# A change to a kernel

A Trainium2 kernel in raw Bass. Each change is traced through the code before it is run; then its result is given, and at the end why.

## The inputs

From the reference program:

~~~python
D_MODEL = 1024
BATCH = 1
SEQ = 512
DEPTH = 1
CHUNK = 64
N_MIXERS = 3
N_LAYERS_A = len(range(0, DEPTH, N_MIXERS))
N_LAYERS_B = len(range(1, DEPTH, N_MIXERS))
N_LAYERS_C = len(range(2, DEPTH, N_MIXERS))
RMS_EPS = 1e-6
D_FF = 4 * D_MODEL
CONV_W = 4
GDN_DK = 128
GDN_DV = 128
GDN_HEADS = D_MODEL // GDN_DK
GDN_QK = GDN_HEADS * GDN_DK
GDN_V = GDN_HEADS * GDN_DV
GDN_CONV_CH = 2 * GDN_QK + GDN_V
GDN_IN = GDN_CONV_CH + GDN_V + 2 * GDN_HEADS
S5_GROUP = 16
S5_GROUPS = D_MODEL // S5_GROUP
S5_STATE = 64
M2_INNER = 2 * D_MODEL
M2_HEAD_DIM = 64
M2_HEADS = M2_INNER // M2_HEAD_DIM
M2_GROUPS = 8
M2_HPG = M2_HEADS // M2_GROUPS
M2_STATE = 128
M2_BC = M2_GROUPS * M2_STATE
M2_CONV_CH = M2_INNER + 2 * M2_BC
M2_IN = M2_INNER + M2_CONV_CH + M2_HEADS
HEAD_DIM = 64
CONV_HEADS = 4
ATTN_HEADS = 8
SGU_HEADS = 4
CONV_W_2 = CONV_HEADS * HEAD_DIM
ATTN_W = ATTN_HEADS * HEAD_DIM
SGU_W = SGU_HEADS * HEAD_DIM
D_MIX = CONV_W_2 + ATTN_W + SGU_W
CONV_WIDTH = 3
def setup_inputs(seed=0):
    out = dict(first_inputs(seed))
    for name, value in second_inputs(seed + 1).items():
        if name != "x":
            out[name + "_2"] = value
    return out
def setup_inputs(seed=0):
    import zlib
    import numpy as np
    out = dict(_drawn_inputs(seed))
    spreads = {}
    factors = {'norm_mlp_g': 2.73,
     'gdn_o_norm_g': 3.709,
     'q_norm_g_2': 5.472,
     'k_norm_g_2': 7.43,
     'sgu_norm_g_2': 6.456,
     'sgu_b_2': 4.743,
     'norm3_g_2': 35.703}
    for name, (base, spread) in spreads.items():
        noise = np.random.default_rng([zlib.crc32(name.encode()), seed]).standard_normal(out[name].shape)
        drawn = base * np.exp(spread * noise) if base else spread * noise
        out[name] = __import__('jax').numpy.asarray(drawn.astype(out[name].dtype))
    for name, factor in factors.items():
        out[name] = (out[name] * factor).astype(out[name].dtype)
    return out
~~~

## The kernel

This version passes the check below. Parts that the changes do not touch are left out, as marked.

~~~python
from contextlib import ExitStack
import numpy as np
import concourse.bass as bass
from concourse import mybir
ACT = mybir.ActivationFunctionType
ALU = mybir.AluOpType
F32 = mybir.dt.float32
F32R = mybir.dt.float32r
P = 128
T = 512
D = 1024
KT = D // P
H = 8
C = T // P
EPS = 1e-6
LEVELS = 7
FF_GROUPS = 4
PAIRS = 4
TAPS = 4
HD = 64
TAPS2 = 3
LN_EXP = "natural_log_exp_and_others"
NEG = -1e30
U_OUT1 = 4 * H
U_FF1 = U_OUT1 + KT
U_PLE = U_FF1 + 16 * FF_GROUPS
# ... lines 27 to 29 left out
U_FF2 = U_OUT2 + KT
U_GATE = U_FF2 + 16 * FF_GROUPS
U_END = U_GATE + KT
PC = {}
# ... lines 34 to 40 left out
ZAT = ((0, 0, 0), (1, 0, T), (2, 0, 2 * T), (1, 3 * P, T + 3 * P))
ZBANK = ((0, T), (T, T), (2 * T, 2 * P))
ZW = 2 * T + 2 * P
CST = 1024
class Unit:
    def __init__(self, const, reg=0, per=0):
        if isinstance(reg, int):
            const, reg, per = const + reg * per, 0, 0
        assert per % 4 == 0
        self.const, self.reg, self.per = const, reg, per
    def plus(self, n):
        return Unit(self.const + n, self.reg, self.per)
    def number(self, n=0):
        return self.const + n if self.per == 0 else self.reg * self.per + (self.const + n)
    def half(self, n=0):
        return self.const // 2 + n if self.per == 0 else self.reg * (self.per // 2) + (self.const // 2 + n)
    def known_below(self, n):
        return self.per == 0 and self.const < n
def build(nc, a, out):
    ctx = ExitStack()
    with ctx:
        def sb(name, shape, dt=F32):
            return ctx.enter_context(nc.sbuf_tensor(name, shape, dt))
        def bank(name):
            return ctx.enter_context(nc.psum_tensor(name, [P, T], F32))
        def sem(name):
            return ctx.enter_context(nc.semaphore(name))
        h = sb("h", [P, KT, T])
        xh, xl = sb("xh", [P, KT, T], F32R), sb("xl", [P, KT, T], F32R)
        yh, yl = sb("yh", [P, KT, T], F32R), sb("yl", [P, KT, T], F32R)
        raw = [sb(f"raw{n}", [P, D]) for n in range(2)]
        wh = [sb(f"wh{n}", [P, D], F32R) for n in range(4)]
        wl = [sb(f"wl{n}", [P, D], F32R) for n in range(4)]
        cst = sb("cst", [P, CST])
# ... lines 75 to 83 stand in the diff
        def ch(ap, c):
            return ap[:, c * P:(c + 1) * P]
        def c3(ap):
            return ap.rearrange("p (c t) -> p c t", c=C)
        def ch5(ap, n):
            return ap[:, n * T:(n + 1) * T]
# ... lines 90 to 103 left out
        def over_chunks(m):
            return m.unsqueeze(1).broadcast_to([P, C, P])
        def halves(ap, n, second):
            return ap.rearrange("p (g two s) -> p g two s", two=2, s=1 << n)[:, :, second, :]
# ... lines 108 to 115 stand in the diff
        graw, gs, grow, brow = W(7), W(8), W(9), W(10)
        decs, Lts, qkd = [W(11), M(0)], [W(12), W(15)], W(13)
        Tts, TT0, Xe = [W(16)[:, 0:P], W(16)[:, P:2 * P]], W(16)[:, 2 * P:3 * P], W(16)[:, 3 * P:3 * P + HD]
        TT, Xl, kb, kd, vb = W(17), W(18)[:, 0:C * HD], W(19), W(20), W(21)
        nw, qd, vn, egs, osq, yb = W(22), W(23), W(24), [W(25), M(1)], W(26), W(27)
        ktoks, ksq = [M(2), M(3)], M(4)
        S = W(28)[:, 0:P]
# ... lines 123 to 129 left out
        acc = [bank(f"acc{n}") for n in range(2)]
        ps = [bank(f"ps{n}") for n in range(6)]
        proj = nc.dram_tensor("proj", (P, KT, T), F32, kind="Internal").ap()
        rows = nc.dram_tensor("rows", (2, C, H, P), F32, kind="Internal").ap()
        s_par, s_x, s_cst, s_wab = sem("params_in"), [sem(f"x_in{n}") for n in range(4)], sem("const_in"), sem("wab_in")
        w_in = [sem(f"weights_in{n}") for n in range(2)]
        hi_done, lo_done, unit_done = sem("hi_done"), sem("lo_done"), sem("unit_done")
        evac = [sem(f"acc_evacuated{n}") for n in range(2)]
        sqs, accs_t, rs_mm, lnd, rst = sem("squares"), sem("sq_sums"), sem("rstd_mm"), sem("ln_done"), sem("rstd_ready")
        xh_done, xl_done = sem("xh_done"), sem("xl_done")
        g_act, g_dve, g_pe, g_dma = sem("gate_act"), sem("gate_dve"), sem("gate_pe"), sem("gate_rows_out")
        rows_in, conv_st = sem("rows_in"), sem("conv_steps")
        bsk_d, kbkd_d, t_zero, t64_d = sem("v_scale"), sem("kb_kd_done"), sem("t_zeroed"), sem("t_halves")
        k_silu, q_silu, v_silu, g_silu = sem("k_silu"), sem("q_silu"), sem("v_silu"), sem("gate_silu")
# ... lines 144 to 152 stand in the diff
        w_d, nw_d, v_d, vn_d, su_d, s_d, o_d = (sem("w_done"), sem("nw_done"), sem("v_done"), sem("vn_done"),
                                                sem("state_mm"), sem("s_done"), sem("o_done"))
        osq_d, oss_d, oln, ors, o1_d, yb_d, yh_d, yl_d = (sem("o_squared"), sem("o_sums"), sem("o_ln"), sem("o_rstd"),
                                                   sem("o_scaled"), sem("y_done"), sem("yh_done"), sem("yl_done"))
# ... lines 157 to 162 left out
        y_free = sem("yh_read")
# ... lines 164 to 214 left out
        def u_v(j):
            return u_q(j).plus(1)
        def u_g(j):
            return u_q(j).plus(2)
        def conv_at(sec, j):
            if sec == 1:
# ... lines 221 to 226 stand in the diff
            return (u_q, u_k, u_v)[sec](j)
        block = ctx.enter_context(nc.Block())
        def exists(u):
            return u.per != 0 or u.const < U_END
        def load_unit(sp, n, b):
            if not isinstance(n, int) or n >= 2:
                sp.wait_ge(lo_done, n - 1)
            sp.dma_start(raw[b][:].unsqueeze(1), a["weights"][:, bass.ds(n, 1), :]).then_inc(w_in[b], 16)
        def load_units(sp, first, last):
            with sp.Fori(first // 2, last // 2) as n:
                for b in range(2):
                    load_unit(sp, n * 2 + b, b)
        def slot(u):
            if u.per == 0 and u.const == U_OUT1 + 4:
                return xh[:, 6:8, :].rearrange("p k t -> p (k t)"), xl[:, 6:8, :].rearrange("p k t -> p (k t)")
            return wh[u.const % 4], wl[u.const % 4]
        def slot_free(u):
            return u.number({U_OUT1 + 4: -4, U_OUT1 + 8: -7}.get(u.const, -3) if u.per == 0 else -3)
        def split_hi(act, u):
            act.wait_ge(w_in[u.const % 2], u.half(1) * 16)
            if not u.known_below(4):
                act.wait_ge(unit_done, slot_free(u))
            nc.scalar.activation(slot(u)[0][:], raw[u.const % 2][:], ACT.Copy).then_inc(hi_done, 1)
        def split_lo(dve, u):
            dve.wait_ge(hi_done, u.number(1))
            if not u.known_below(4):
                dve.wait_ge(unit_done, slot_free(u))
            hi, lo = slot(u)
            nc.vector.tensor_tensor(lo[:], raw[u.const % 2][:], hi[:].bitcast(F32), ALU.subtract).then_inc(lo_done, 1)
# ... lines 256 to 259 left out
        def unit_steps(pe, u, mh, ml, gate=None, order=range(KT), freed=None):
# ... lines 261 to 277 left out
        def run_unit(pe, u, mh, ml, gate=None, order=range(KT), freed=None):
            for _ in unit_steps(pe, u, mh, ml, gate, order, freed):
                pass
        @block.sync
        def _(sp):
            sp.dma_start(par[:, 0:NPAR], a["params"]).then_inc(s_par, 16)
            load_unit(sp, 0, 0)
            for n in range(4):
                sp.dma_start(h[:, 2 * n:2 * n + 2, :],
                             a["xT"].rearrange("(k p) t -> p k t", p=P)[:, 2 * n:2 * n + 2, :]).then_inc(s_x[n], 16)
                if n == 1:
                    sp.dma_start(keep[:], a["keep"]).then_inc(s_keep, 16)
            sp.dma_start(W(21)[:, 0:2 * P], a["w_ab"]).then_inc(s_wab, 16)
            load_unit(sp, 1, 1)
            sp.dma_start(cst[:, 0:5 * 16], a["levels"]).then_inc(s_cst, 16)
            load_units(sp, 2, U_OUT1 + 4)
            sp.wait_ge(xsg_d, 3 * H + 1)
            sp.dma_start(cst[:], a["cst2"]).then_inc(s_cst, 16)
            load_units(sp, U_OUT1 + 4, U_FF1)
            sp.wait_ge(o_d, H)
# ... lines 298 to 307 stand in the diff
            sp.wait_ge(out_d, 16 * KT)
        def pe_gate_steps(pe):
            def mm():
# ... lines 311 to 481 left out
                def step():
                    tx_group(pe, i, r, True, early)
                    if r == 1 and past:
                        pe_norm(pe, b - 1)
# ... lines 486 to 519 left out
                def step():
                    pe.wait_ge(vn_d, b * 4 + c + 1)
                    if c == 0 and past:
                        pe.wait_ge(oln, b)
                        pe.wait_ge(o1_d, b)
                    if c < C - 1:
                        nc.tensor.matmul(ps[4][:, 0:P], ch(kd, c), ch(vn, c), start=True, stop=True).then_inc(su_d, 1)
                    last = nc.tensor.matmul(ch(ps[5], c), ch(vn, c), ch(qkd, c), start=(c == 0), stop=True)
                    if c == C - 1:
                        last.then_inc(o_d, 1)
# ... lines 530 to 607 left out
        def pe_gdn(pe):
            def units(i):
# ... lines 610 to 621 left out
            todo = units(H - 1)
            pe_period(pe, H - 1, SHORT_FILL, pe_head_steps(pe, H - 1), todo)
            for _ in todo:
                pass
# ... lines 626 to 650 stand in the diff
        accb, rstd = W(27), W(28)
        yl_done = sem("hidden_split")
        hid_sq, hid_h = sem("hidden_squared"), sem("hidden_hi")
        def pe_pair_steps(pe, i):
            b = i - 1
            past = not isinstance(i, int) or i > 1
            def vtok():
                u = Unit(U_ATT - 4 + 2, i, 4)
                pe.wait_ge(evac[u.const % 2], u.half(1))
# ... lines 660 to 682 left out
                def step():
                    pe.wait_ge(ew_d, (b * 2 + n + 1) * 3)
                    for kb in (0, 1, 3, 2):
                        for qb in range(kb, C):
                            at = ZAT[C - 1 - qb][2] + kb * P
                            last = nc.tensor.transpose(zps(n, kb, ZAT[kb][1] + (qb - kb) * P, P), rz[n][:, at:at + P], ident)
                        if kb != 1:
                            last.then_inc(tr_d, 1)
# ... lines 691 to 712 left out
        def pe_proj(pe, n):
            u = U_PLE + n
            pe.wait_ge(lo_done, u + 1)
            if n == 0:
                pe.wait_ge(p_lo, 1)
            else:
                pe.wait_ge(evac[(u - 1) % 2], (u - 1) // 2 + 1)
            for m in range(4):
                for k in range(2):
                    hi, lo = ch(wh[u % 4], k * 4 + m), ch(wl[u % 4], k * 4 + m)
                    nc.tensor.matmul(ps[2 + m][:], hi, ph[:, k, :], start=(k == 0), stop=False)
                    nc.tensor.matmul(ps[2 + m][:], hi, pl[:, k, :], start=False, stop=False)
                    mm = nc.tensor.matmul(ps[2 + m][:], lo, ph[:, k, :], start=False, stop=(k == 1))
                mm.then_inc(unit_done if m == 3 else ple_mm, 1)
        ATT_FILL = [0, 14, 7, 4, 7]
        QK_AT = (22, 26)
        def pe_att(pe, i, head, project):
            normed = not (isinstance(i, int) and i == PAIRS)
            if not head:
                pe.wait_ge(s_cst, 32)
                def gate(k):
                    pe.wait_ge(xl_done, 2 * KT + k + 1)
# ... lines 735 to 793 left out
        def pe_final(pe):
            for n in range(KT):
                def gate(k):
                    pe.wait_ge(xl_done, 4 * KT + k + 1)
                run_unit(pe, Unit(U_GATE + n), xh, xl, gate if n == 0 else None)
# ... lines 799 to 801 left out
        def _(pe):
# ... lines 803 to 812 stand in the diff
                pe_att(pe, i, True, True)
# ... lines 814 to 816 left out
            firsts = [unit_steps(pe, Unit(U_OUT2 + n), yh, yl, mixed_gate, order) for n in range(2)]
            for unit in firsts:
                for _ in range(4):
                    next(unit)
            for unit in firsts:
                for _ in unit:
# ... lines 823 to 831 stand in the diff
            nc.scalar.activation(dst, src, ACT.Ln, scale=scale, bias=EPS).then_inc(lnd, 1)
            act.wait_ge(lnd, n)
            nc.scalar.activation(dst, dst, ACT.Exp, scale=-0.5).then_inc(rst, 1)
        def act_gate_steps(act):
            def s1():
# ... lines 837 to 839 left out
                nc.scalar.activation(small[:, 64:96], small[:, 64:96], ACT.Exp, scale=-1.0).then_inc(g_act, 1)
# ... lines 841 to 1079 left out
        def act_norm_tile(act, m, b, half, gname):
            n = act_nrm[0]
            act_nrm[0] += 1
            act.wait_ge(evac[b], half)
            nc.scalar.activation(xh[:, m, :], h[:, m, :], ACT.Copy, scale=pc(gname, m)).then_inc(xh_done, 1)
            if n > KT:
                act.wait_ge(accs_t, n - KT)
            nc.scalar.activation(W(26), h[:, m, :], ACT.Square).then_inc(sqs, 1)
            if gname == "fn_g":
# ... lines 1089 to 1118 stand in the diff
            act.wait_ge(ln_sem, n)
            nc.scalar.activation(buf, buf, ACT.Exp, scale=-0.5).then_inc(rs_sem, 1)
        def act_proj(act, n):
            u = U_PLE + n
            split_hi(act, Unit(u + 2))
# ... lines 1124 to 1248 left out
        def _(act):
# ... lines 1250 to 1257 left out
            for k in range(KT):
                nc.scalar.activation(W(11 + k), h[:, k, :], ACT.Square).then_inc(sqs, 1)
# ... lines 1260 to 1264 left out
            for n in range(KT):
                u = Unit(U_OUT1 + n)
# ... lines 1267 to 1276 stand in the diff
                act_att(act, i, True, True)
            act_att(act, PAIRS, True, True)
            act_conv_sgu(act)
            for n in range(KT):
# ... lines 1281 to 1290 stand in the diff
                dve.wait_ge(g_pe, 1)
                nc.vector.tensor_tensor(W(22), ps[1][:], xrstd, ALU.mult).then_inc(g_dve, 1)
            def s2a():
                dve.wait_ge(g_pe, 2)
                src = ps[2][:, 0:64].rearrange("p (c x h) -> p x c h", x=2, c=C)
                dtb = par[:, PC["dt_b"][0]:PC["dt_b"][1]].unsqueeze(1).broadcast_to([P, C, H])
                nc.vector.tensor_tensor(small[:, 0:32].rearrange("p (c h) -> p c h", c=C), src[:, 0], dtb,
                                        ALU.add).then_inc(g_dve, 1)
                nc.vector.tensor_copy(small[:, 32:64].rearrange("p (c h) -> p c h", c=C), src[:, 1]).then_inc(g_dve, 1)
# ... lines 1300 to 1604 left out
        def dve_stream_tile(dve, m, u, gname):
            dve_stream_add(dve, m, u)
            if gname is not None:
                dve_stream_norm(dve, m, gname)
# ... lines 1609 to 1612 left out
        def dve_stream_norm(dve, m, gname):
# ... lines 1614 to 1625 left out
            if gname == "fn_g":
                dve.wait_ge(sqs2, m + 1)
                if m == 0:
                    ins = nc.vector.tensor_copy(sum2, sq2)
                else:
# ... lines 1631 to 1659 stand in the diff
            nc.vector.tensor_tensor(dst, acc[u.const % 2][:], tscale, ALU.mult).then_inc(evac[u.const % 2], 1)
        def dve_att(dve, i, head, project):
            b = i - 1
            past = not isinstance(i, int) or i > 1
# ... lines 1664 to 1674 left out
            def suffix(n):
                def scan(j):
                    at, w = q_region(j)
# ... lines 1678 to 1797 left out
            def gate(t):
                dve.wait_ge(sg_mm, t + 1)
                bias = bsT[:, t * P:(t + 1) * P].unsqueeze(1).broadcast_to([P, C, P])
                nc.vector.tensor_tensor(c3(sgy[t]), c3(ps[2 + t][:]), bias, ALU.add).then_inc(sg_b, 1)
                dve.wait_ge(sg_b, t + 1)
                nc.vector.tensor_tensor(sgy[t], sgy[t], ch5(uv, t), ALU.mult).then_inc(sg_y, 1)
# ... lines 1804 to 1838 left out
        def _(dve):
# ... lines 1840 to 1874 left out
            for n in range(KT):
                u = Unit(U_OUT1 + n)
                dve_stream_add(dve, n, u)
                if n > 0:
                    dve_stream_norm(dve, n - 1, "mlp_g")
# ... lines 1880 to 1889 stand in the diff
                dve_att(dve, i, True, True)
            dve_att(dve, PAIRS, True, True)
            dve_conv_sgu(dve)
            for n in range(KT):
# ... lines 1894 to 1903 stand in the diff
    keep = np.concatenate([j == i, j >= 0, j <= i, (j % 32 == i)[:, :32]], axis=1).astype(np.float32)
# ... lines 1905 to 1912 left out
    second = np.concatenate([np.where(i >= j, NEG, 0.0), np.where(j // HD == i // HD, 1.0, 0.0)], axis=1).astype(np.float32)
    return keep, levels, second
def pack(weights):
    def unit(w, col, row=0):
        return w[row:row + D, col:col + P].reshape(KT, P, P).transpose(1, 0, 2).reshape(P, D)
    w_in, w_out, w1, w2, w_in2, w_out2, w12, w22, proj, gate = weights
    units = [unit(w_in, D)]
# ... lines 1920 to 1928 stand in the diff
    for j in range(PAIRS):
# ... lines 1930 to 1936 stand in the diff
def kernel(**x):
# ... lines 1938 to 1940 left out
def launch(x, bacc, run):
# ... lines 1942 to 1952 left out
    keep, levels, second = constants()
# ... lines 1954 to 1970 left out
~~~

## The check

Each version is built for the chip and then run in the instruction-level simulator with its race detector on. The run must end, and the outputs must be finite and agree with the reference within bounds. A version can fail by a data race, a semaphore race, a deadlock, NaN or inf, wrong values, a read of memory that it has not written, or a refusal by the build. The simulator fills memory that was never written with NaN and refuses most reads of bytes that still belong to an earlier tile.

## Change 1, to the kernel above

~~~diff
--- before.py
+++ after.py
@@ -75,9 +75,18 @@
         keep = sb("kept", [P, 3 * P + 32])
         par = sb("par", [P, NPAR + KT + 1])
         xpad = sb("xpad", [P, T + 4])
-        work = sb("work", [P, 29 * T])
+        with ExitStack() as once:
+            work = once.enter_context(nc.sbuf_tensor("work", [P, 29 * T], F32))
+            more = once.enter_context(nc.sbuf_tensor("more", [P, 5 * T], F32))
+        r_turn = sb("turned_tokens", [P, 12 * T], F32R)
+        sb("work12", [P, 2 * T])
+        r_hi = sb("sums_hi", [P, 3 * T], F32R)
+        sb("work17", [P, 2 * T])
+        r_lo = sb("sums_lo", [P, 3 * T], F32R)
+        sb("work22", [P, 7 * T])
+        r_first = sb("turned_first", [P, 4 * T], F32R)
+        sb("more4", [P, T])
         ident, ones, tri, eye = keep[:, 0:P], keep[:, P:2 * P], keep[:, 2 * P:3 * P], keep[:, 3 * P:]
-        more = sb("more", [P, 5 * T])
         osh, osl, ones_r = sb("osh", [P, T], F32R)[:], sb("osl", [P, T], F32R)[:], sb("ones_r", [P, P], F32R)[:]
         def W(n, m=1):
             return work[:, n * T:(n + m) * T]
@@ -108,8 +117,8 @@
         def pc(name, n=0):
             lo = {"fn_g": NPAR, "q_g8": NPAR + KT}.get(name) or PC[name][0]
             return par[:, lo + n:lo + n + 1]
-        def M(n):
-            return more[:, n * T:(n + 1) * T]
+        def M(n, m=1):
+            return more[:, n * T:(n + m) * T]
         kcs, qc, vc, sq, dbeta = [W(0), W(14)], W(1), W(2), W(3), W(4)
         T64, xrstd = W(5)[:, 0:C * HD], W(6)
         Tis = [W(5)[:, 2 * P:3 * P], W(5)[:, 3 * P:]]
@@ -144,9 +153,9 @@
         ksq_d, kap_d, lnk_d, sk_d = sem("k_squared"), sem("k_sums"), sem("k_ln"), sem("k_norm")
         ua_d, a_d, qsq_d, osum_d = (sem("decay_gap"), sem("decay_beta"), sem("q_squared"), sem("o_q_summed"))
         rhoc_d, tap3_d = sem("v_row_scale"), sem("first_taps")
-        kk_d, qk_d, ktr_d, vtr_d = sem("kk_done"), sem("qk_done"), sem("k_transposed"), sem("v_transposed")
+        kk_d, qk_d, ktr_d, vtr_d = sem("kk_done_then_products"), sem("qk_done"), sem("k_transposed"), sem("v_transposed_then_sums_hi")
         dec_d, dm_d, eg_d = sem("decay_exp"), sem("decay_masked"), sem("eg_done")
-        lt_d, qkd_d, ktok_d, vb_d, qd_d = (sem("lt_done"), sem("qkd_done"), sem("k_by_token"),
+        lt_d, qkd_d, ktok_d, vb_d, qd_d = (sem("lt_done_then_product_sums"), sem("qkd_done_then_weight_sums"), sem("k_by_token_then_product_copied"),
                                            sem("vb_done"), sem("qd_done"))
         xg_d, xsg_d, xs6_d, txg_d = sem("x_group"), sem("x_group_masked"), sem("x_last_copied"), sem("tx_group")
         te_d, tte_d, tl_d, ttl_d = sem("t_early"), sem("tt_early"), sem("t_late"), sem("tt_late")
@@ -221,6 +230,20 @@
                 return 0 if j == 0 else 3 * j - 2
             return (3 * j + 2 if j < H - 1 else 3 * H - 2) + (sec == 2)
         k_kept, l_kept = sem("k_kept"), sem("l_kept")
+        prod_d, mcp_d, post_d, sum_d, sumh_d = kk_d, ktok_d, lt_d, qkd_d, vtr_d
+        def quad(ap):
+            return ap.rearrange("p (k t) -> p k t", k=4)
+        Th = [quad(r_first[:, 0:D])] + [quad(r_turn[:, n * D:(n + 1) * D]) for n in (0, 2, 4)]
+        Tl = [quad(r_first[:, D:])] + [quad(r_turn[:, n * D:(n + 1) * D]) for n in (1, 3, 5)]
+        Tf = [quad(ap) for ap in (M(2, 2), W(2, 2), W(6, 2), W(10, 2))]
+        X1 = quad(W(14, 4))
+        Sh, Sl, Sf, S4f = r_hi[:], r_lo[:], W(19, 3), M(4)
+        HT = T // 2
+        lo_t, hi_t = slice(0, HT), slice(HT, T)
+        parts4 = W(22, 2).rearrange("p (n t) -> p n t", t=HT)
+        m1, u2, u4, m7 = (parts4[:, n, :] for n in range(4))
+        def cnt(const, j, per):
+            return const + j * per if isinstance(j, int) else j * per + const
         def now(j):
             return 0 if isinstance(j, int) and j == 0 else 1
         def unit_of(sec, j):
@@ -298,10 +321,12 @@
             sp.dma_start(praw, a["pT"].rearrange("(k p) t -> p k t", p=P)).then_inc(p_in, 16)
             load_units(sp, U_FF1, U_FF2)
             sp.wait_ge(y_lo, 4)
+            load_units(sp, U_FF2, U_FF2 + 62)
+            sp.wait_ge(unit_done, U_FF2 + 58)
             for n in range(2):
                 sp.wait_ge(pp_out[n], 16)
                 sp.dma_start(pp3[:, 4 * n:4 * n + 4, :], proj[:, 4 * n:4 * n + 4, :]).then_inc(pp_in, 16)
-            load_units(sp, U_FF2, U_END)
+            load_units(sp, U_FF2 + 62, U_END)
             for m in range(KT):
                 sp.wait_ge(h_final, m + 1)
                 sp.dma_start(out[m * P:(m + 1) * P, :], h[:, m, :]).then_inc(out_d, 16)
@@ -626,25 +651,77 @@
             out_steps = pe_out_steps(pe)
             pe_period(pe, H, LAST_FILL, pe_head_steps(pe, H), out_steps)
             next(out_steps)
-        def pe_mlp(pe, base, g, x0, first, freed=None):
-            for n in range(KT):
-                u = Unit(base + n, g, 16)
-                if first and n == 0:
-                    def gate(k):
-                        pe.wait_ge(xl_done, x0 + k + 1)
-                    run_unit(pe, u, xh, xl, gate)
+        def mlp_no(base):
+            return 0 if base == U_FF1 else 1
+        def hid_count(base, n=0):
+            return mlp_no(base) * 32 + n
+        def pe_ff2(pe, u, half, count=None, freed=None):
+            b, (whi, wlo) = u.const % 2, slot(u)
+            pe.wait_ge(lo_done, u.number(1))
+            pe.wait_ge(evac[b], u.half(0))
+            for t, dst in ((0, acc[b]), (1, ps[4 + b])):
+                for k in range(4):
+                    if t == 0 and count is not None:
+                        pe.wait_ge(yl_done, cnt(count[0] + k + 1, *count[1:]))
+                    hi, lo, y = ch(whi, 4 * t + k), ch(wlo, 4 * t + k), 4 * half + k
+                    nc.tensor.matmul(dst[:], hi, yh[:, y, :], start=(k == 0), stop=False)
+                    nc.tensor.matmul(dst[:], hi, yl[:, y, :], start=False, stop=False)
+                    mm = nc.tensor.matmul(dst[:], lo, yh[:, y, :], start=False, stop=(k == 3))
+                    if t == 1 and k == 3:
+                        mm.then_inc(unit_done, 1)
+                    elif t == 0 and k == 3 and freed is not None:
+                        mm.then_inc(freed, 1)
+        def pe_pair(pe, base, j, p, u):
+            pe.wait_ge(lo_done, u.number(2))
+            for b in range(2):
+                pe.wait_ge(evac[b], u.half(-1))
+            def product(dst, hi, lo, mh, ml, done=None):
+                for k in range(4):
+                    nc.tensor.matmul(dst, ch(hi, k), mh(k), start=(k == 0), stop=False)
+                    nc.tensor.matmul(dst, ch(hi, k), ml(k), start=False, stop=False)
+                    mm = nc.tensor.matmul(dst, ch(lo, k), mh(k), start=False, stop=(k == 3))
+                    if k == 2 and done is not None:
+                        mm.then_inc(done, 1)
+                mm.then_inc(prod_d, 1)
+            def t_of(n):
+                return lambda k: Th[n][:, k, :], lambda k: Tl[n][:, k, :]
+            def x_of(first, half):
+                return lambda k: xh[:, first + k, half], lambda k: xl[:, first + k, half]
+            s_hi, s_lo = [ch5(Sh, n) for n in range(3)], [ch5(Sl, n) for n in range(3)]
+            a_hi, a_lo = [ch5(wh[0], n) for n in range(2)], [ch5(wl[0], n) for n in range(2)]
+            d_hi, d_lo = [ch5(wh[1], n) for n in range(2)], [ch5(wl[1], n) for n in range(2)]
+            product(ps[2][:, lo_t], s_hi[1], s_lo[1], *t_of(1))
+            product(ps[1][:, lo_t], a_hi[0], a_lo[0], *x_of(0, lo_t))
+            product(ps[3][:, lo_t], s_hi[0], s_lo[0], *t_of(0))
+            pe.wait_ge(mcp_d, cnt(H + 24 * mlp_no(base) + 2 * p + 1, j, 8))
+            product(ps[1][:, hi_t], s_hi[2], s_lo[2], *t_of(2))
+            product(ps[0][:, lo_t], a_hi[1], a_lo[1], *x_of(4, lo_t))
+            product(ps[0][:, hi_t], d_hi[0], d_lo[0], *x_of(4, hi_t), unit_done)
+            pe.wait_ge(post_d, cnt(H + 60 * mlp_no(base) + 5 * p + 1, j, 20))
+            product(ps[2][:, hi_t], d_hi[1], d_lo[1], *t_of(3), unit_done)
+        def pe_mlp(pe, base, x0, freed=None):
+            def ff1(n):
+                def gate(k):
+                    pe.wait_ge(xl_done, x0 + k + 1)
+                run_unit(pe, Unit(base + n), xh, xl, gate if n == 0 else None)
+                if n == 0:
                     rstd_mm(pe, x0)
-                else:
-                    run_unit(pe, u, xh, xl)
-            for n in range(KT):
-                u = Unit(base + KT + n, g, 16)
-                gate = None
-                if n == 0:
-                    def gate(k):
-                        pe.wait_ge(yl_done, hid_count(base, g) + k + 1)
-                run_unit(pe, u, yh, yl, gate, freed=freed if n == KT - 1 else None)
-        def hid_count(base, g):
-            return (0 if base == U_FF1 else FF_GROUPS * KT) + g * KT
+            for n in range(6):
+                ff1(n)
+            pe_ff2(pe, Unit(base + 6), 0, (hid_count(base), 0, 0))
+            pe_ff2(pe, Unit(base + 7), 0)
+            for n in range(8, 10):
+                ff1(n)
+            pe_ff2(pe, Unit(base + 10), 0)
+            pe_ff2(pe, Unit(base + 11), 0)
+            with pe.Fori(0, 3) as j:
+                for q in range(4):
+                    at = base + 12 + 4 * q
+                    pe_pair(pe, base, j, q, Unit(at, j, 16))
+                    pe_ff2(pe, Unit(at + 2, j, 16), 1 - q // 2, (hid_count(base, 4 + 2 * q), j, 8) if q % 2 == 0 else None)
+                    pe_ff2(pe, Unit(at + 3, j, 16), 1 - q // 2)
+            for n in range(4):
+                pe_ff2(pe, Unit(base + 60 + n), 1, (hid_count(base, 28), 0, 0) if n == 0 else None, freed if n == 0 else None)
         def rstd_mm(pe, sums):
             pe.wait_ge(accs_t, sums)
             nc.tensor.matmul(ps[0][:], ones, accb, start=True, stop=True).then_inc(rs_mm, 1)
@@ -803,10 +880,7 @@
             pe_gdn(pe)
             for n in range(5, KT):
                 run_unit(pe, Unit(U_OUT1 + n), yh, yl)
-            pe_mlp(pe, U_FF1, 0, KT, True)
-            with pe.Fori(1, FF_GROUPS - 1) as g:
-                pe_mlp(pe, U_FF1, g, 0, False)
-            pe_mlp(pe, U_FF1, FF_GROUPS - 1, 0, False, freed=y_free)
+            pe_mlp(pe, U_FF1, KT, freed=y_free)
             pe_att(pe, 0, False, True)
             pe_att(pe, 1, True, True)
             with pe.Fori(2, PAIRS) as i:
@@ -823,9 +897,7 @@
                     pass
             for n in range(2, KT):
                 run_unit(pe, Unit(U_OUT2 + n), yh, yl)
-            pe_mlp(pe, U_FF2, 0, 3 * KT, True)
-            with pe.Fori(1, FF_GROUPS) as g:
-                pe_mlp(pe, U_FF2, g, 0, False)
+            pe_mlp(pe, U_FF2, 3 * KT)
             pe_final(pe)
         def act_rstd(act, n, src, dst, scale):
             act.wait_ge(rs_mm, n)
@@ -1089,30 +1161,89 @@
                 if m > 0:
                     act.wait_ge(sums2, m)
                 nc.scalar.activation(sq2, h[:, m, :], ACT.Square, scale=pc("fin_g", m)).then_inc(sqs2, 1)
-        def act_mlp(act, base, g, first, last, gname):
-            for n in range(KT):
-                u = Unit(base + n, g, 16)
-                split_hi(act, u.plus(2))
-                if first and n == 0:
+        def act_hidden(act, base, u, n, y, src, dst, j=0):
+            count = hid_count(base, n)
+            act.wait_ge(evac[u.const % 2], u.half(1))
+            if count > 0 or not isinstance(j, int):
+                act.wait_ge(yl_done, cnt(count - (u.const % 2 if dst is hs2 else 0), j, 8))
+            nc.scalar.activation(dst, src, ACT.Square).then_inc(hid_sq, 1)
+            act.wait_ge(hid_sq, cnt(count + 1, j, 8))
+            nc.scalar.activation(yh[:, y, :], dst, ACT.Copy).then_inc(hid_h, 1)
+        def act_sums_hi(act, base, j, p):
+            m = mlp_no(base)
+            act.wait_ge(sum_d, cnt(H + 61 * m + 13 + 4 * p + 3, j, 16))
+            if p > 0 or not isinstance(j, int):
+                act.wait_ge(prod_d, cnt(H + 84 * m + 7 * p - 3, j, 28))
+            nc.scalar.activation(Sh, Sf, ACT.Copy).then_inc(sumh_d, 1)
+        def act_first_hi(act, u):
+            act.wait_ge(w_in[0], u.half(1) * 16)
+            act.wait_ge(unit_done, u.number(-3))
+            nc.scalar.activation(wh[0][:], raw[0][:], ACT.Copy).then_inc(hi_done, 1)
+        def act_last_hi(act, base, j, p, u):
+            m = mlp_no(base)
+            act.wait_ge(sum_d, cnt(H + 61 * m + 13 + 4 * p + 4, j, 16))
+            nc.scalar.activation(ch5(wh[1], 0), S4f, ACT.Copy).then_inc(sumh_d, 1)
+            act.wait_ge(unit_done, u.number(-2))
+            nc.scalar.activation(ch5(wh[1], 1), ch5(raw[1], 1), ACT.Copy).then_inc(hi_done, 1)
+        def act_pair(act, base, j, p, u, y, ahead):
+            m = mlp_no(base)
+            split_hi(act, u.plus(2))
+            split_hi(act, u.plus(3))
+            act.wait_ge(prod_d, cnt(H + 84 * m + 7 * p + 2, j, 28))
+            nc.scalar.activation(m1, ps[1][:, lo_t], ACT.Copy).then_inc(mcp_d, 1)
+            act.wait_ge(prod_d, cnt(H + 84 * m + 7 * p + 4, j, 28))
+            nc.scalar.activation(m7, ps[1][:, hi_t], ACT.Copy).then_inc(mcp_d, 1)
+            if ahead:
+                act_sums_hi(act, base, j, p + 1)
+                act_first_hi(act, u.plus(4))
+            else:
+                split_hi(act, u.plus(4))
+            act_hidden(act, base, u, 8 + 2 * p, y, hr, hs, j)
+            if ahead:
+                act_last_hi(act, base, j, p + 1, u.plus(4))
+            else:
+                split_hi(act, u.plus(5))
+            act_hidden(act, base, u.plus(1), 9 + 2 * p, y + 1, hr2, hs2, j)
+        def act_mlp(act, base, gname):
+            m = mlp_no(base)
+            for n in range(4):
+                split_hi(act, Unit(base + n + 2))
+                if n == 0:
                     act_rstd(act, 2 if base == U_FF1 else 3, ps[0][:], rstd, 1.0 / D)
-                cnt = hid_count(base, g) + n
-                act.wait_ge(evac[u.const % 2], u.half(1))
-                if not isinstance(cnt, int) or cnt > 0:
-                    act.wait_ge(yl_done, cnt)
-                nc.scalar.activation(hs, hr, ACT.Square).then_inc(hid_sq, 1)
-                act.wait_ge(hid_sq, cnt + 1)
-                nc.scalar.activation(yh[:, n, :], hs, ACT.Copy).then_inc(hid_h, 1)
-            for n in range(KT):
-                u = Unit(base + KT + n, g, 16)
+                act_hidden(act, base, Unit(base + n), n, n, hr, hs)
+                if n == 0:
+                    for k in range(4):
+                        nc.scalar.activation(X1[:, k, :], h[:, k, :], ACT.Copy, scale=pc("mlp_g" if m == 0 else "n2_g", k)).then_inc(sumh_d, 1)
+            for n in range(4, 6):
+                split_hi(act, Unit(base + n + 2))
+                act_hidden(act, base, Unit(base + n), n, n, hr, hs)
+                for t in (0, 1) if n == 4 else (2, 3):
+                    act.wait_ge(sum_d, H + 61 * m + (1, 5, 9, 13)[t])
+                    nc.scalar.activation(Th[t], Tf[t], ACT.Copy).then_inc(sumh_d, 1)
+            for n in range(6, 8):
+                split_hi(act, Unit(base + n + 2))
+            for n in range(8, 10):
+                split_hi(act, Unit(base + n + 2))
+                act_hidden(act, base, Unit(base + n), n - 2, n - 2, hr, hs)
+            act_sums_hi(act, base, 0, 0)
+            act_first_hi(act, Unit(base + 12))
+            act_last_hi(act, base, 0, 0, Unit(base + 12))
+            with act.Fori(0, 2) as j:
+                for q in range(4):
+                    act_pair(act, base, j, q, Unit(base + 12 + 4 * q, j, 16), (0, 2, 4, 6)[q], True)
+            for q in range(4):
+                act_pair(act, base, 0, 8 + q, Unit(base + 44 + 4 * q), (0, 2, 4, 6)[q], q < 3)
+            for q in range(4):
+                u = Unit(base + 60 + q)
                 if exists(u.plus(2)):
                     split_hi(act, u.plus(2))
-                if last and base == U_FF1 and n == KT - 1:
+                if base == U_FF1 and q == 3:
                     act.wait_ge(p_in, 16)
                     act.wait_ge(y_free, 1)
                     nc.scalar.activation(ph, praw, ACT.Copy).then_inc(p_hi, 1)
-                if last:
-                    act_norm_tile(act, n, u.const % 2, u.half(1), gname)
-        hr, hs = W(24), W(25)
+                for t in range(2):
+                    act_norm_tile(act, 2 * q + t, u.const % 2, u.half(1), gname)
+        hr, hs, hr2, hs2 = W(24), W(25), W(18), W(17)
         def act_rsqrt(act, buf, src, scale, summed, summed_n, ln_sem, rs_sem, n):
             act.wait_ge(summed, summed_n)
             nc.scalar.activation(buf, src, ACT.Ln, scale=scale, bias=EPS).then_inc(ln_sem, 1)
@@ -1267,10 +1398,7 @@
                 for ahead in OUT_AHEAD[n]:
                     split_hi(act, u.plus(ahead))
                 act_norm_tile(act, n, u.const % 2, u.half(1), "mlp_g")
-            act_mlp(act, U_FF1, 0, True, False, None)
-            with act.Fori(1, FF_GROUPS - 1) as g:
-                act_mlp(act, U_FF1, g, False, False, None)
-            act_mlp(act, U_FF1, FF_GROUPS - 1, False, True, "fn_g")
+            act_mlp(act, U_FF1, "fn_g")
             act_att(act, 0, False, True)
             act_att(act, 1, True, True)
             with act.Fori(2, PAIRS) as i:
@@ -1281,10 +1409,7 @@
                 u = Unit(U_OUT2 + n)
                 split_hi(act, u.plus(2))
                 act_norm_tile(act, n, u.const % 2, u.half(1), "n2_g")
-            act_mlp(act, U_FF2, 0, True, False, None)
-            with act.Fori(1, FF_GROUPS - 1) as g:
-                act_mlp(act, U_FF2, g, False, False, None)
-            act_mlp(act, U_FF2, FF_GROUPS - 1, False, True, "n3_g")
+            act_mlp(act, U_FF2, "n3_g")
             act_final(act)
         def dve_gate_steps(dve):
             def s1():
@@ -1631,29 +1756,165 @@
                     dve.wait_ge(sums2, m)
                     ins = nc.vector.tensor_tensor(sum2, sum2, sq2, ALU.add)
                 ins.then_inc(sums2, 1)
-        def dve_mlp(dve, base, g, first, last, gname):
-            for n in range(KT):
-                u = Unit(base + n, g, 16)
-                b = u.const % 2
-                split_lo(dve, u.plus(2))
-                cnt = hid_count(base, g) + n
-                dve.wait_ge(unit_done, u.number(1))
-                if first and n == 0:
-                    dve.wait_ge(rst, 2 if base == U_FF1 else 3)
-                if not isinstance(cnt, int) or cnt > 0:
-                    dve.wait_ge(hid_sq, cnt)
-                nc.vector.scalar_tensor_tensor(out=hr, in0=acc[b][:], scalar=0.0, in1=rstd, op0=ALU.max,
-                                               op1=ALU.mult).then_inc(evac[b], 1)
-                dve.wait_ge(hid_h, cnt + 1)
-                nc.vector.tensor_tensor(yl[:, n, :], hs, yh[:, n, :].bitcast(F32), ALU.subtract).then_inc(yl_done, 1)
-            for n in range(KT):
-                u = Unit(base + KT + n, g, 16)
+        def dve_relu(dve, base, n):
+            u, count = Unit(base + n), hid_count(base, n if n < 6 else n - 2)
+            b = u.const % 2
+            dve.wait_ge(unit_done, u.number(1))
+            if n == 0:
+                dve.wait_ge(rst, 2 if base == U_FF1 else 3)
+            if count > 0:
+                dve.wait_ge(hid_sq, count)
+            nc.vector.scalar_tensor_tensor(out=hr, in0=acc[b][:], scalar=0.0, in1=rstd, op0=ALU.max,
+                                           op1=ALU.mult).then_inc(evac[b], 1)
+        def dve_hidden_lo(dve, base, n, y, src, j=0):
+            dve.wait_ge(hid_h, cnt(hid_count(base, n) + 1, j, 8))
+            nc.vector.tensor_tensor(yl[:, y, :], src, yh[:, y, :].bitcast(F32), ALU.subtract).then_inc(yl_done, 1)
+        def dve_ff2(dve, u, q):
+            b = u.const % 2
+            dve.wait_ge(unit_done, u.number(1))
+            nc.vector.tensor_tensor(h[:, 2 * q, :], acc[b][:], h[:, 2 * q, :], ALU.add)
+            nc.vector.tensor_tensor(h[:, 2 * q + 1, :], ps[4 + b][:], h[:, 2 * q + 1, :], ALU.add).then_inc(evac[b], 1)
+        def dve_turned(dve, base):
+            m = mlp_no(base)
+            made = H + 61 * m
+            f = Tf
+            def gain(k):
+                return pc("mlp_g" if m == 0 else "n2_g", k)
+            def t1():
+                dve.wait_ge(sumh_d, H + 32 * m + 4)
+                nc.vector.tensor_tensor(f[0], X1[:, :, hi_t], X1[:, :, lo_t], ALU.subtract).then_inc(sum_d, 1)
+            def t2():
+                dve.wait_ge(sum_d, made + 1)
+                for k in range(4):
+                    nc.vector.scalar_tensor_tensor(out=f[1][:, k, :], in0=h[:, 4 + k, hi_t], scalar=gain(4 + k),
+                                                   in1=f[0][:, k, :], op0=ALU.mult, op1=ALU.subtract).then_inc(sum_d, 1)
+            def t3():
+                for k in range(4):
+                    nc.vector.scalar_tensor_tensor(out=f[2][:, k, :], in0=h[:, 4 + k, hi_t], scalar=gain(4 + k),
+                                                   in1=X1[:, k, hi_t], op0=ALU.mult, op1=ALU.subtract).then_inc(sum_d, 1)
+            def t4():
+                dve.wait_ge(sum_d, made + 5)
+                for k in range(4):
+                    nc.vector.scalar_tensor_tensor(out=f[3][:, k, :], in0=h[:, 4 + k, lo_t], scalar=gain(4 + k),
+                                                   in1=f[1][:, k, :], op0=ALU.mult, op1=ALU.subtract).then_inc(sum_d, 1)
+            def low(n):
+                def step():
+                    dve.wait_ge(sumh_d, H + 32 * m + 4 + n + 1)
+                    nc.vector.tensor_tensor(Tl[n], f[n], Th[n].bitcast(F32), ALU.subtract)
+                return step
+            return [t1, t2, t3, t4] + [low(n) for n in range(4)]
+        def dve_sums(dve, base, j, p, u):
+            made = H + 61 * mlp_no(base) + 13 + 4 * p
+            f = [ch5(Sf, n) for n in range(3)]
+            a11, a21, a22 = ch5(raw[0], 0), ch5(raw[1], 0), ch5(raw[1], 1)
+            for b in range(2):
+                dve.wait_ge(w_in[b], u.half(1) * 16)
+            if p > 0 or not isinstance(j, int):
+                dve.wait_ge(prod_d, cnt(H + 84 * mlp_no(base) + 7 * p - 3, j, 28))
+            nc.vector.tensor_tensor(f[0], a21, a22, ALU.add).then_inc(sum_d, 1)
+            nc.vector.tensor_tensor(f[2], a11, a21, ALU.subtract).then_inc(sum_d, 1)
+            dve.wait_ge(sum_d, cnt(made + 1, j, 16))
+            nc.vector.tensor_tensor(f[1], f[0], a11, ALU.subtract).then_inc(sum_d, 1)
+        def dve_last_sum(dve, base, j, p, u):
+            made = H + 61 * mlp_no(base) + 13 + 4 * p
+            dve.wait_ge(sum_d, cnt(made + 3, j, 16))
+            if p > 0 or not isinstance(j, int):
+                dve.wait_ge(prod_d, cnt(H + 84 * mlp_no(base) + 7 * p - 1, j, 28))
+            else:
+                dve.wait_ge(unit_done, u.number(-2))
+            nc.vector.tensor_tensor(S4f, ch5(raw[0], 1), ch5(Sf, 1),
+                                    ALU.subtract).then_inc(sum_d, 1)
+        def dve_sums_lo(dve, base, j, p):
+            dve.wait_ge(sumh_d, cnt(H + 32 * mlp_no(base) + 8 + 2 * p + 1, j, 8))
+            dve.wait_ge(sum_d, cnt(H + 61 * mlp_no(base) + 13 + 4 * p + 4, j, 16))
+            nc.vector.tensor_tensor(Sl, Sf, Sh.bitcast(F32), ALU.subtract)
+        def dve_pair_lo(dve, base, j, p, u):
+            dve.wait_ge(hi_done, u.number(1))
+            dve.wait_ge(unit_done, u.number(-3))
+            nc.vector.tensor_tensor(wl[0][:], raw[0][:], wh[0][:].bitcast(F32), ALU.subtract).then_inc(lo_done, 1)
+            dve.wait_ge(sumh_d, cnt(H + 32 * mlp_no(base) + 8 + 2 * p + 2, j, 8))
+            nc.vector.tensor_tensor(ch5(wl[1], 0), S4f, ch5(wh[1], 0).bitcast(F32), ALU.subtract)
+            dve.wait_ge(hi_done, u.number(2))
+            dve.wait_ge(unit_done, u.number(-2))
+            nc.vector.tensor_tensor(ch5(wl[1], 1), ch5(raw[1], 1), ch5(wh[1], 1).bitcast(F32), ALU.subtract).then_inc(lo_done, 1)
+        def two(ap):
+            return ap.rearrange("p (n t) -> p n t", n=2)
+        def dve_pair(dve, base, j, p, u, y, q, ahead):
+            m = mlp_no(base)
+            made, added, copied = H + 84 * m + 7 * p, H + 60 * m + 5 * p, H + 24 * m + 2 * p
+            split_lo(dve, u.plus(2))
+            split_lo(dve, u.plus(3))
+            dve.wait_ge(mcp_d, cnt(copied + 1, j, 8))
+            nc.vector.tensor_tensor(u2, ps[2][:, lo_t], m1, ALU.add).then_inc(post_d, 1)
+            dve.wait_ge(prod_d, cnt(made + 3, j, 28))
+            dve.wait_ge(post_d, cnt(added + 1, j, 20))
+            nc.vector.tensor_tensor(u4, ps[3][:, lo_t], u2, ALU.add).then_inc(post_d, 1)
+            if ahead:
+                dve_sums(dve, base, j, p + 1, u.plus(4))
+            dve.wait_ge(mcp_d, cnt(copied + 2, j, 8))
+            dve.wait_ge(post_d, cnt(added + 2, j, 20))
+            dve.wait_ge(hid_sq, cnt(hid_count(base, 8 + 2 * p), j, 8))
+            nc.vector.tensor_tensor(two(hr2), parts4[:, 1:3, :], m7.unsqueeze(1).broadcast_to([P, 2, HT]), ALU.add).then_inc(post_d, 1)
+            dve.wait_ge(prod_d, cnt(made + 6, j, 28))
+            nc.vector.tensor_tensor(two(hr), two(ps[0][:]), parts4[:, 0:3:2, :], ALU.add).then_inc(post_d, 1)
+            if ahead:
+                dve_last_sum(dve, base, j, p + 1, u.plus(4))
+            dve.wait_ge(post_d, cnt(added + 4, j, 20))
+            nc.vector.scalar_tensor_tensor(out=hr, in0=hr, scalar=0.0, in1=rstd, op0=ALU.max, op1=ALU.mult).then_inc(evac[0], 1)
+            if ahead:
+                dve_sums_lo(dve, base, j, p + 1)
+            else:
+                split_lo(dve, u.plus(4))
+            dve.wait_ge(prod_d, cnt(made + 7, j, 28))
+            nc.vector.tensor_tensor(hr2[:, lo_t], ps[2][:, hi_t], hr2[:, lo_t], ALU.add).then_inc(post_d, 1)
+            dve_hidden_lo(dve, base, 8 + 2 * p, y, hs, j)
+            dve.wait_ge(post_d, cnt(added + 5, j, 20))
+            nc.vector.scalar_tensor_tensor(out=hr2, in0=hr2, scalar=0.0, in1=rstd, op0=ALU.max, op1=ALU.mult).then_inc(evac[1], 1)
+            if ahead:
+                dve_pair_lo(dve, base, j, p + 1, u.plus(4))
+            else:
+                split_lo(dve, u.plus(5))
+            dve_hidden_lo(dve, base, 9 + 2 * p, y + 1, hs2, j)
+            dve_ff2(dve, u.plus(2), q)
+            dve_ff2(dve, u.plus(3), q + 1)
+        def dve_mlp(dve, base, gname):
+            t1, t2, t3, t4, l1, l2, l3, l4 = dve_turned(dve, base)
+            beside = ((), (t1, t2), (t3,), (t4,), (), (l1, l2))
+            for n in range(6):
+                split_lo(dve, Unit(base + n + 2))
+                dve_relu(dve, base, n)
+                for step in beside[n]:
+                    step()
+                dve_hidden_lo(dve, base, n, n, hs)
+            for n in range(6, 8):
+                split_lo(dve, Unit(base + n + 2))
+                (l3, l4)[n - 6]()
+                dve_ff2(dve, Unit(base + n), n - 6)
+            for n in range(8, 10):
+                split_lo(dve, Unit(base + n + 2))
+                dve_relu(dve, base, n)
+                dve_hidden_lo(dve, base, n - 2, n - 2, hs)
+            dve_sums(dve, base, 0, 0, Unit(base + 12))
+            dve_last_sum(dve, base, 0, 0, Unit(base + 12))
+            dve_sums_lo(dve, base, 0, 0)
+            dve_pair_lo(dve, base, 0, 0, Unit(base + 12))
+            dve_ff2(dve, Unit(base + 10), 2)
+            dve_ff2(dve, Unit(base + 11), 3)
+            with dve.Fori(0, 2) as j:
+                for q in range(4):
+                    dve_pair(dve, base, j, q, Unit(base + 12 + 4 * q, j, 16), 2 * q, 2 * (q % 2), True)
+            for q in range(4):
+                dve_pair(dve, base, 0, 8 + q, Unit(base + 44 + 4 * q), 2 * q, 2 * (q % 2), q < 3)
+            for q in range(4):
+                u = Unit(base + 60 + q)
                 if exists(u.plus(2)):
                     split_lo(dve, u.plus(2))
-                if last and base == U_FF1 and n == KT - 1:
+                if base == U_FF1 and q == 3:
                     dve.wait_ge(p_hi, 1)
                     nc.vector.tensor_tensor(pl, praw, ph.bitcast(F32), ALU.subtract).then_inc(p_lo, 1)
-                dve_stream_tile(dve, n, u, gname if last else None)
+                dve_ff2(dve, u, q)
+                for t in range(2):
+                    dve_stream_norm(dve, 2 * q + t, gname)
         def dve_take(dve, i, n, dst):
             u = Unit(U_ATT + n, i, 4)
             dve.wait_ge(unit_done, u.number(1))
@@ -1880,10 +2141,7 @@
                 for ahead in OUT_AHEAD[n]:
                     split_lo(dve, u.plus(ahead))
             dve_stream_norm(dve, KT - 1, "mlp_g")
-            dve_mlp(dve, U_FF1, 0, True, False, None)
-            with dve.Fori(1, FF_GROUPS - 1) as g:
-                dve_mlp(dve, U_FF1, g, False, False, None)
-            dve_mlp(dve, U_FF1, FF_GROUPS - 1, False, True, "fn_g")
+            dve_mlp(dve, U_FF1, "fn_g")
             dve_att(dve, 0, False, True)
             dve_att(dve, 1, True, True)
             with dve.Fori(2, PAIRS) as i:
@@ -1894,10 +2152,7 @@
                 u = Unit(U_OUT2 + n)
                 split_lo(dve, u.plus(2))
                 dve_stream_tile(dve, n, u, "n2_g")
-            dve_mlp(dve, U_FF2, 0, True, False, None)
-            with dve.Fori(1, FF_GROUPS - 1) as g:
-                dve_mlp(dve, U_FF2, g, False, False, None)
-            dve_mlp(dve, U_FF2, FF_GROUPS - 1, False, True, "n3_g")
+            dve_mlp(dve, U_FF2, "n3_g")
             dve_final(dve)
 def constants():
     j, i = np.mgrid[0:P, 0:P]
@@ -1920,9 +2175,16 @@
     for i in range(H):
         units += [unit(w_in, sec * D + j * P) for sec, j in ((1, i + 1), (0, i), (2, i), (3, i)) if j < H]
     units += [unit(w_out, m * P) for m in range(KT)]
-    mlp = [[unit(a, g * D + n * P) for n in range(KT)] + [unit(b, n * P, g * D) for n in range(KT)]
-           for a, b in ((w1, w2), (w12, w22)) for g in range(FF_GROUPS)]
-    units += sum(mlp[:FF_GROUPS], [])
+    def second(w, g, n):
+        two = w[g * T:(g + 1) * T, 2 * n * P:(2 * n + 2) * P].reshape(4, P, 2, P)
+        return two.transpose(1, 2, 0, 3).reshape(P, D)
+    def mlp(a, b):
+        both = [unit(a, n * P) for n in range(4)]
+        for g in range(7):
+            for n in (0, 2):
+                both += [unit(a, ((g + 1) * 4 + n + t) * P) for t in range(2)] + [second(b, g, n + t) for t in range(2)]
+        return both + [second(b, 7, n) for n in range(4)]
+    units += mlp(w1, w2)
     units += [proj[:, n * T:(n + 1) * T].reshape(2, P, T).transpose(1, 0, 2).reshape(P, D) for n in range(2)]
     heads = 2 * HD * PAIRS
     conv = 2 * P
@@ -1930,7 +2192,7 @@
         units += [unit(w_in2, 3 * conv + sec * heads + j * P) for sec in range(4)]
     units += [unit(w_in2, sec * conv + t * P) for t in range(2) for sec in (1, 2, 0)]
     units += [unit(w_out2, m * P) for m in range(KT)]
-    units += sum(mlp[FF_GROUPS:], [])
+    units += mlp(w12, w22)
     units += [unit(gate, m * P) for m in range(KT)]
     assert len(units) == U_END
     return np.stack(units, axis=1)
~~~

### Trace

1. The diff, hunk by hunk.
 - Memory: `work` (29T) and `more` (5T) are taken in `once` and released. `r_turn` (W0–11), `r_hi` (W14–16), `r_lo` (W19–21) and `r_first` (M0–3) are laid over the same bytes, with fillers.
 - Semaphores: `kk_d`, `ktok_d`, `lt_d`, `qkd_d` and `vtr_d` gain second uses as `prod_d`, `mcp_d`, `post_d`, `sum_d` and `sumh_d`.
 - Views: `Th`, `Tl`, `Tf`, `X1`, `Sh`, `Sl`, `Sf`, `S4f`, and four half tiles in W22–23.
 - Sync: the `proj` reload moves behind `unit_done` U_FF2+58.
 - PE: `pe_ff2` (acc, ps4, ps5), `pe_pair` (seven half-size products in ps0–ps3), new `pe_mlp`.
 - ACT and DVE: matching sums, splits, hidden tiles and h updates.
 - `pack`: new unit order.

2. Overlay sizes: 12+2+3+2+3+7+4+1 = 34T, equal to 29T+5T. Th[1..3] are W0–1, W4–5, W8–9; Tl[1..3] are W2–3, W6–7, W10–11, the same bytes as Tf[1..3]. Tl[0] is M2–3, equal to Tf[0]. Sl equals Sf. Each low part is therefore an in-place DVE subtract of equal shape, with no shifted overlap. X1 (W14–17) meets Sh and hs2, both written after the turning steps. This closes.

3. Algebra. Per unit, columns 0:T are K tiles 0–3. So A11=`raw[0]` first half, A12=`raw[0]` second half, A21 and A22=`raw[1]`. Code sums: S1=A21+A22, S3=A11−A21, S2=S1−A11, S4=A12−S2. Tokens: T1=B12−B11, T2=B22−T1, T3=B22−B12, T4=B21−T2. Then `hr` = (M2+M1, M3+U4) and `hr2` = (U2+M7+M4, U4+M7), with U2=M1+M6, U4=U2+M5. These are C11, C12, C21 and C22, with the sign of T4 matching the addition. Values are right.

4. Packing. Base+0..5 hold hidden tiles 0–5, base+6,7 the first `second(b,0,·)` units, base+8,9 hidden 6,7, base+10,11 the rest of group 0. From base+12 each four units are two hidden columns and two second-layer units. Base+12 brings hidden 8,9 beside group 1, hidden 4–7, which is `half` 1. Pair q=2 uses half 0. Last, base+60..63 use group 7 on half 1. 4+7·8+4 = 64 units. This closes.

5. Semaphore totals per MLP: products 12·7=84; copies 24; post 12·5=60; sums 1+4+4+4+48=61; high parts 4+4+24=32. All match the constants. The starting value H of the reused semaphores comes from omitted GDN lines.

6. PSUM. M1 is in ps1 low and M7 goes to ps1 high. Is ACT still reading the bank? `pe.wait_ge(mcp_d, ...+1)` orders it. M4 into ps2 high waits `post_d` +1, the read of ps2 low. The DVE read of ps0 waits product 6. The next pair waits `evac[b]` at `u.half(-1)`: for base+12 that is base/2+5, which covers base+8 and base+9. For base+16 it covers base+12 and base+13, hence all reads of ps0–ps3. The Trainium skill says `first_mm` clears bits, not data, and no half group is still open when the other starts. No collision.

7. Scratch reuse. `hr` and `hr2` wait `hid_sq` at 8+2p, so both earlier squares have read them. `hs` waits all earlier `yl_done`; `hs2` waits count−1, which covers the previous pair. Pair q overwrites yh 2q and 2q+1 only after its products, which follow the older second-layer reads on PE. This closes.

8. Deadlock. For pair U: DVE splits U+2 and U+3, whose slots wait for units through U−2 and U−1. Raw for U+4 needs `lo_done` U+3, already issued. `dve_sums` needs product 4, which needs only `mcp_d` +1 from ACT. M4 needs only `post_d` +1. ACT reaches `act_sums_hi` after m7, and DVE issues those sums before waiting for `mcp_d` +2. No cycle.

9. Release of the weight slots. `product` contains `if k == 2 and done is not None: mm.then_inc(done, 1)`, with k running 0..3. So `unit_done` rises before the three k=3 matmuls. Which reuse relies on it?
 - `wh[0]`: `act_first_hi` waits `u.number(-3)` = U+1, raised within M3. The slot is read only by M1 and M2, both earlier in PE order, and MATMULs complete in program order by the Trainium skill (TensorE). Closed.
 - `wh[1]` first half, S4: its copy waits `sum_d` +4, and `dve_last_sum` waits `7 * p - 1`, the sixth product of the previous pair, i.e. all of M3. Closed.
 - `wh[1]` second half: `act.wait_ge(unit_done, u.number(-2))`, then `nc.scalar.activation(ch5(wh[1], 1), ch5(raw[1], 1), ACT.Copy)`.

10. Numbers for the last item. Pair 0 at U=base+12; the next u is base+16, so the wait is base+14, reached by `product(ps[2][:, hi_t], d_hi[1], d_lo[1], *t_of(3), unit_done)` at k=2. Still to run are two matmuls reading `ch(d_hi[1], 3)`, which is `wh[1][:, 896:1024]`, and one reading the low part. ACT writes columns 512:1024 of that tensor.

11. Does another wait order them? ACT's preceding `act_hidden` waits `evac[0]`, raised by DVE after `post_d` +4, needing product 6 only. The S4 increment also comes before DVE's `prod_d` made+7 wait. The `yl_done` wait covers earlier pairs only. The wait on `evac[1]`, which does follow product 7, stands in the `act_hidden` call after `act_last_hi`. Nothing orders the k=3 reads of M4 before this write.

12. The low slot: `dve_pair_lo` comes after DVE's own `prod_d` made+7 wait, so `wl[1]` is safe. In the last pair `split_hi(act, u.plus(5))` for base+61 waits `slot_free` = base+58, again raised at M4's k=2, and writes all of `wh[1]`. The same gap occurs there. The sync wait on U_FF2+58 has the same early signal, but the address of `pp3` is left out.

13. How likely is damage? After product 6 ACT's path runs through the DVE add, S4, relu, then the square and copy, while M4 needs a dozen short matmuls. The real write would usually come late, so values probably stay right. A detector of unordered accesses would still object; one needing overlap in time might not.

14. Weighing: algebra, counts, banks and progress hold. The first fault is the unordered reuse of `wh[1]`'s second half, on every pair that prepares a successor. The forecast is a data race, with a pass possible if the detector sees only overlap in time.

Verdict before the run: it fails with a data race (chance of passing: 35 in 100).

### Result

The version failed with a data race.

~~~text
RaceCondition: Single-core race (core 0)
WRITE(wh1) without proper synchronization with prior op READ(wh1) which is PE instruction #2940, but this WRITE is only synchronized with PE instructions through #2938.
Prior Instruction I-2376 :  PE Matmult out=[dt.float32@ps2_set+256:[[512, 128], [1, 256]]] in=[dt.float32r@turned_tokens_set+5888:[[6144, 128], [1, 256]], dt.float32r@wh1_set+896:[[1024, 128], [1, 128]]] start_tensor_calc=False stop_tensor_calc=False tile_size=(128, 128) tile_position=(0, 0) 
Current Instruction I-6474 : ACT Activation wait:S[unit_done]>=R[Activation_tmp_6471] out=[dt.float32r@wh1_set+512:[[1024, 128], [1, 512]]] in=[dt.float32@raw1_set+512:[[1024, 128], [1, 512]], 0, 1, 0] func=ActivationFunctionType.Copy  update:S[hi_done]++1
~~~

## Trying a fix

Steps 9 to 12 found this fault. ACT I-6474 writes `wh1` columns 512:1024 while PE I-2376 still reads columns 896:1024 for `ps2+256`; `unit_done` covers PE #2938, not #2940. ACT needs the seventh `prod_d` count, also before the last pair's `split_hi`; sync likely needs it for `pp3`.

~~~diff
--- before.py
+++ after.py
@@ -324,4 +324,5 @@
             load_units(sp, U_FF2, U_FF2 + 62)
             sp.wait_ge(unit_done, U_FF2 + 58)
+            sp.wait_ge(prod_d, H + 168)
             for n in range(2):
                 sp.wait_ge(pp_out[n], 16)
@@ -1185,4 +1186,5 @@
             nc.scalar.activation(ch5(wh[1], 0), S4f, ACT.Copy).then_inc(sumh_d, 1)
             act.wait_ge(unit_done, u.number(-2))
+            act.wait_ge(prod_d, cnt(H + 84 * m + 7 * p, j, 28))
             nc.scalar.activation(ch5(wh[1], 1), ch5(raw[1], 1), ACT.Copy).then_inc(hi_done, 1)
         def act_pair(act, base, j, p, u, y, ahead):
@@ -1203,4 +1205,5 @@
                 act_last_hi(act, base, j, p + 1, u.plus(4))
             else:
+                act.wait_ge(prod_d, cnt(H + 84 * m + 7 * p + 7, j, 28))
                 split_hi(act, u.plus(5))
             act_hidden(act, base, u.plus(1), 9 + 2 * p, y + 1, hr2, hs2, j)
~~~

`act_last_hi` receives the next pair's `p`, so `7 * p` counts every product of the previous pair, including its k=3 matmuls. The last pair adds seven itself, and both MLPs together make 168. M4 waits only for `post_d` +1, which DVE raises earlier, so no cycle arises. The starting count H rests on left-out lines. Another race, first hidden by this one, is the main risk, above all around `pp3`, whose address is not printed. Chance of passing: 76 in 100.

The patched version failed with a data race.

~~~text
PsumBankConflict: PSUM bank conflict (core 0): PE WRITE(ps5) and the earlier DVE READ(ps5) both use PSUM bank 7, partitions 0-31, and nothing orders them: the earlier instruction is DVE instruction #947 and engine PE is only synchronized with DVE instructions through #945. Two engines may not access one 2048-byte PSUM bank within the same 32-partition quadrant at the same time, reads included and whether or not their bytes overlap (here partitions 0-127 on DVE and 0-127 on PE): the bank is one single-ported RAM per partition and the hardware does not arbitrate. On trn2 the NEFF runs to completion and NRT reports TRAINIUM_NC_ERROR_TYPE_PSUM_COLLISION (NRT_EXEC_COMPLETED_WITH_ERR, code 1004), a colliding read can return corrupted data and a colliding Activation or DVE write is mostly dropped; measured for every pairing of a PE write, an Activation read or write and a DVE read or write in one block, clean across quadrants and across banks. Order the two with a semaphore wait, or put them on different banks. (neuron-cc's scheduler fences such pairs, in a pass concourse does not run; Tile
~~~

### A second try, on top of the first

The `wh1` fault no longer shows; another race that it hid does. The printed message, cut after "Tile", has PE writing `ps5` unordered after DVE read #947, with PE synchronized through #945. That fits the end of the first MLP. At q=3 DVE issues the `pl` subtract that raises `p_lo` (likely #945), then the `acc` add and the `ps[4 + b]` add of `dve_ff2` for base+63, which is `ps[5]`. For n=0, `pe_proj` waits `lo_done` and `p_lo` only, then writes `ps[2 + m]`, up to `ps[5]`. Change 1 set this off when `pe_ff2` and `dve_ff2` began using ps4 and ps5. PE needs the `evac[1]` increment of unit 103, carried by that very read. The wait already printed for n=1 gives it once it stands outside `else`.

~~~diff
--- before.py
+++ after.py
@@ -794,6 +794,5 @@
             if n == 0:
                 pe.wait_ge(p_lo, 1)
-            else:
-                pe.wait_ge(evac[(u - 1) % 2], (u - 1) // 2 + 1)
+            pe.wait_ge(evac[(u - 1) % 2], (u - 1) // 2 + 1)
             for m in range(4):
                 for k in range(2):
~~~

For n=0, u is 104, so PE waits for `evac[1]` at 52, the count for odd units through 103, whose last increment sits on the `ps5` read. The `ps4` read of base+62 comes earlier on DVE. That increment needs only base+63's matmuls, already issued, so no cycle arises. Later phases, including the `pp3` reload and the second MLP, may still hide a fault in left-out lines, which keeps the forecast cautious. Chance of passing: 75 in 100.

The patched version passed the check.

The pass confirms the patch as a whole, by the check alone and not on a chip. The `act_last_hi` wait and the moved `evac` wait cure the two reported races. The wait before `split_hi(act, u.plus(5))` follows from the printed lines, and the sync wait on `prod_d` is a precaution for `pp3`, whose address stands in left-out lines. The first try says that ACT writes while PE still reads; the message shows only that nothing orders the two. No run tested either alone. At n=0 `pe_proj` also gives up overlapping m=0 to 2, which need no wait on `ps5`.

## Why change 1 failed

The rule that decides both faults is the one in the messages, and the Trainium skill's overview agrees: engines synchronize only through semaphores. An increment on one of these PE or DVE instructions vouches for the instruction that carries it and those before it on its engine, and says nothing of later ones.

For the first fault, the early `unit_done` is harmless for `wh[0]`, last read before M3, but not for the tail of `wh[1]`. Before the change these slots were filled and read through `split_hi` and `run_unit`; that `run_unit` releases a slot at its last read likely follows from left-out lines.

The second fault adds the bank rule. Per the Trainium skill's PSUM page, two engines may not use one PSUM bank in the same quadrant at once, and the hardware does not arbitrate. Of DVE's instructions, `p_lo` orders only the subtract that carries it and those that DVE issued before it. Before the change the last DVE reads of the MLP stood in `dve_stream_add`, whose lines are left out; they likely touched `acc` alone, and so no bank that `pe_proj` writes.

On a chip the `wh[1]` write is equally unordered, but whether it lands before M4's last reads was not timed, and damage is not shown.

The trace in hindsight. The forecast was right. Steps 9 to 11 decided it: the k=2 increment, the `u.number(-2)` wait and the unread `wh[1]` tail. Step 12's same gap at base+61 is closed by the patched version's own wait there. Its early signal at U_FF2+58 gets a wait as well, though whether `pp3` needed it rests on left-out lines.

False: step 6's "No collision" and step 14's claim that the banks hold; its claim on progress stands. Step 6 checked the banks inside the pairs and not the handover to `pe_proj`, where m=3 writes `ps[5]`. The run of the first try reported that conflict. The patched version orders it with the wait on `evac[1]` at 52.

Step 13's timing is a guess. Step 5's start value H rests on left-out lines.

To carry over. When a slot's release is attached to a matmul before the last of its product, check for each reuse of that slot that every later matmul reads a different slot, or other columns than the reuse writes, or that another wait orders the reuse after those reads. When a bank gains a new reader, recheck the next phase's first write to it.
